# A change to a kernel

A Trainium2 kernel in Tile. Each change is traced through the code before it is run; then its result is given, and at the end why.

## The inputs

From the reference program:

~~~python
D_MODEL = 1024
BATCH = 1
SEQ = 256
DEPTH = 2
GRID_W = 64
Q_BLOCK = 128
EPS = 1e-6
A_HEADS = 8
A_KV_HEADS = 2
A_GROUP = A_HEADS // A_KV_HEADS
A_HEAD_DIM = 64
AXIAL_THETA = 10000.0
B_HEADS = 8
B_QK_DIM = 32
B_V_DIM = 2 * B_QK_DIM
B_ROT_DIM = B_QK_DIM // 4
ROPE_THETA = 500000.0
C_HEADS = 8
C_Q_RANK = 384
C_KV_RANK = 256
C_NOPE_DIM = 64
C_ROPE_DIM = 32
C_V_DIM = 64
MLA_THETA = 10000.0
N_BRANCH = 3
BRANCH_W = 512
D_FF = 4 * D_MODEL
A_Q_W = A_HEADS * A_HEAD_DIM
A_KV_W = A_KV_HEADS * A_HEAD_DIM
B_QK_W = B_HEADS * 2 * B_QK_DIM
B_V_W = B_HEADS * B_V_DIM
GATE_W = N_BRANCH * D_MODEL
IN_SIZES = (A_Q_W, A_KV_W, A_KV_W, B_QK_W, B_QK_W, B_V_W, C_Q_RANK, C_KV_RANK, C_ROPE_DIM, GATE_W)
IN_COLS = A_Q_W + 2 * A_KV_W + 2 * B_QK_W + B_V_W + C_Q_RANK + C_KV_RANK + C_ROPE_DIM + GATE_W
D_POOL = D_MODEL // 2
POOL_WINDOWS = (2, 4, 8, 16)
N_POOL_GROUPS = len(POOL_WINDOWS)
POOL_GROUP = D_POOL // N_POOL_GROUPS
D_ATTN = D_MODEL // 2
HEAD_DIM = 64
TOP_K = 2
def setup_inputs(seed=0):
    out = dict(first_inputs(seed))
    for name, value in second_inputs(seed + 1).items():
        if name != "x":
            out[name + "_2"] = value
    return out
def setup_inputs(seed=0):
    import zlib
    import numpy as np
    out = dict(_drawn_inputs(seed))
    spreads = {}
    factors = {'a_q_norm': 8.0, 'a_k_norm': 8.0, 'b_subln': 3.457, 'c_q_norm': 8.0, 'c_kv_norm': 8.0}
    for name, (base, spread) in spreads.items():
        noise = np.random.default_rng([zlib.crc32(name.encode()), seed]).standard_normal(out[name].shape)
        drawn = base * np.exp(spread * noise) if base else spread * noise
        out[name] = __import__('jax').numpy.asarray(drawn.astype(out[name].dtype))
    for name, factor in factors.items():
        out[name] = (out[name] * factor).astype(out[name].dtype)
    return out
~~~

## The kernel

This version passes the check below. Parts that the changes do not touch are left out, as marked.

~~~python
import math
import numpy as np
import concourse.bass as bass
import concourse.tile as tile
from concourse import mybir
from concourse.bass import ds
F32 = mybir.dt.float32
F32R = mybir.dt.float32r
I32 = mybir.dt.int32
AF = mybir.ActivationFunctionType
OP = mybir.AluOpType
AX = mybir.AxisListType
PSUM = bass.MemoryType.PSUM
# ... lines 14 to 21 stand in the diff
    spec = []
    for l in range(DEPTH):
        spec += [(f"ln1{l}", 8), (f"ln2{l}", 8), (f"aq{l}", 1), (f"ak{l}", 1), (f"sub{l}", 1),
                 (f"cq{l}", 3), (f"ckv{l}", 2), (f"mix{l}", 8), (f"ffn{l}", 8), (f"pool{l}", 4),
                 (f"attn{l}", 4), (f"lam{l}", 128)]
    spec += [("final", 8)]
    for name, w in spec:
        cols[name] = (at, w)
        at += w
    return cols, at
VCOL, VW = _vector_layout()
def _pack_vectors(i):
    v = np.zeros((128, VW), np.float32)
    def put(name, a):
        c, w = VCOL[name]
        v[:, c:c + w] = a
# ... lines 38 to 41 left out
    for l in range(DEPTH):
        put(f"ln1{l}", fm(i["ln1_g"][l]))
        put(f"ln2{l}", fm(i["ln2_g"][l]))
        put(f"aq{l}", twice(i["a_q_norm"][l]))
        put(f"ak{l}", twice(i["a_k_norm"][l]))
        put(f"sub{l}", twice(i["b_subln"][l]))
        put(f"cq{l}", fm(i["c_q_norm"][l]))
        put(f"ckv{l}", fm(i["c_kv_norm"][l]))
        put(f"mix{l}", fm(i["norm_mix_2"][l]))
        put(f"ffn{l}", fm(i["norm_ffn_2"][l]))
        put(f"pool{l}", fm(i["pool_scale_2"][l]))
        put(f"attn{l}", fm(i["attn_gain_2"][l]))
        put(f"lam{l}", np.broadcast_to(np.asarray(i["b_lambda"][l]).reshape(1, 128), (128, 128)))
    put("final", fm(i["final_g"]))
    return v
TABLES = [[("ident", 128)],
# ... lines 58 to 65 stand in the diff
    for _n, _w in _set:
        TCOL[_n] = (_g, _at, _w)
        _at += _w
TSTART.append(_at)
def _angles(pos, dim, theta):
    inv = np.float32(theta) ** (-np.arange(0, dim, 2, dtype=np.float32) / np.float32(dim))
    return pos.astype(np.float32)[:, None] * inv[None, :].astype(np.float32)
def _shape_tables():
    t = np.zeros((128, TSTART[-1]), np.float32)
    def put(name, a, rows=slice(0, 128)):
        _, c, w = TCOL[name]
        t[rows, c:c + w] = a
# ... lines 78 to 89 left out
    ha, hb, hc = (np.zeros((128, c, n), np.float32) for c, n in ((5, 10), (4, 8), (5, 2)))
# ... lines 91 to 99 left out
    for name, f in (("cos", np.cos), ("sin", np.sin)):
        a = np.concatenate([f(row).T, f(row).T, f(col).T, f(col).T])
        put(name + "_a", np.concatenate([a, a]))
        b = np.zeros((32, S), np.float32) + (1.0 if name == "cos" else 0.0)
        b[:8] = np.concatenate([f(b_ang).T, f(b_ang).T])
        put(name + "_b", np.concatenate([b] * 4))
        put(name + "_c", np.concatenate([f(c_ang).T, f(c_ang).T]), slice(64, 96))
    d = pos[:, None] - pos[None, :]
    n = sum((d >= 0) & (d <= w) & (d % dil == 0) for w, dil in ((128, 1), (512, 4), (2048, 16)))
    m = np.where(n > 0, np.log(np.maximum(n, 1).astype(np.float32)), np.float32(-1e30)).astype(np.float32)
# ... lines 110 to 121 stand in the diff
class _Kernel:
    def __init__(self, tc, I, out, dbg=None):
        self.tc, self.nc, self.I, self.out = tc, tc.nc, I, out
        self.dbg = dbg or {}
# ... lines 126 to 128 left out
    def split(self, hi, lo, raw):
        self.nc.scalar.copy(out=hi, in_=raw)
        self.nc.vector.tensor_tensor(out=lo, in0=raw, in1=hi.bitcast(F32), op=OP.subtract)
    def parts(self, kc, n, m=2):
# ... lines 133 to 135 left out
    def weights(self, src, kc, n, swap=False):
        w, kp = self.parts(kc, n, 2 if kc % 2 == 0 else 3)
        for m, (hi, lo) in enumerate(w):
            raw = self.wraw.tile([128, kp, n], F32, name="raw")
# ... lines 140 to 156 left out
    def mm3(self, out, w, x, start, stop, **kw):
        (wh, wl), (xh, xl) = w, x
        mm = self.nc.tensor.matmul
        mm(out, lhsT=wh, rhs=xh, start=start, stop=False, **kw)
        mm(out, lhsT=wh, rhs=xl, start=False, stop=False, **kw)
        mm(out, lhsT=wl, rhs=xh, start=False, stop=stop, **kw)
# ... lines 163 to 166 left out
        ps = self.pmm.tile([128, 2, S], F32, name="mm")
# ... lines 168 to 173 left out
        ps = self.pmm.tile([128, 2, 256], F32, name="mm")
# ... lines 175 to 180 left out
    def bank(self, shape=(128, 2, S)):
        return self.patt.tile(list(shape), F32, name="att")
# ... lines 183 to 185 left out
    def tab(self, name):
        g, c, w = TCOL[name]
        c -= TSTART[g]
        return self.tabs[g][:, c:c + w]
    def load_tables(self, g, pool):
        n = TSTART[g + 1] - TSTART[g]
        self.tabs[g] = pool.tile([128, n], F32, name=f"tabs{g}", tag="tabs")
        self.nc.scalar.dma_start(self.tabs[g], self.I["tables"][:, TSTART[g]:TSTART[g + 1]])
    def rsqrt(self, a, name):
        v = self.nc.vector
        shape = list(a.shape)
# ... lines 197 to 200 left out
        v.tensor_single_scalar(i, a.bitcast(I32), 1, op=OP.logical_shift_right)
        v.tensor_scalar(y.bitcast(I32), i, -1.0, MAGIC, op0=OP.mult, op1=OP.add)
        v.tensor_scalar(h, a, -0.5, None, op0=OP.mult)
        for _ in range(3):
            v.tensor_tensor(out=t, in0=y, in1=y, op=OP.mult)
            v.tensor_tensor(out=t, in0=t, in1=h, op=OP.mult)
            v.scalar_tensor_tensor(out=y, in0=t, scalar=1.5, in1=y, op0=OP.add, op1=OP.mult)
        return y
    def spread(self, r, tag, dst=None):
        ps = self.bank((128, 2, 128))
        for t in range(2):
            self.nc.tensor.transpose(ps[:, t, :], r[:, t:t + 1].to_broadcast([128, 128]), self.tab("ident"))
        dst = dst if dst is not None else self.act.tile([128, S], F32, name=tag)
        self.nc.scalar.copy(out=dst, in_=ps.rearrange("p a b -> p (a b)"))
# ... lines 215 to 221 stand in the diff
                nc.tensor.matmul(ps[:, t:t + 1], lhsT=acc[:, k, 128 * t:128 * t + 128], rhs=self.ones,
                                 start=(k == 0), stop=(k == j - 1))
        a = self.small.tile([128, 2], F32, name=name + "a")
        nc.vector.tensor_scalar(a, ps, 1.0 / n, EPS, op0=OP.mult, op1=OP.add)
        return self.rsqrt(a, name)
    def norm_split(self, x, gain, tag):
# ... lines 228 to 230 left out
        acc = self.tmp.tile([128, 2, S], F32, name="acc", tag="pn")
        for k in range(0, NCK, 2):
            sq = self.tmp.tile([128, 2, S], F32, name="sq2", tag="z")
            dst = acc if k == 0 else sq
# ... lines 235 to 246 left out
    def rotate(self, u, rot, cos, sin, p0=0, p1=128, m=128):
        nc = self.nc
        n = u.shape[1]
        for c in range(0, n, 2):
# ... lines 251 to 254 left out
            cb = cos[p0:p1, None, :].to_broadcast([p1 - p0, w, S])
# ... lines 256 to 260 left out
    def group_rms(self, u, heads, n, groups, name):
# ... lines 262 to 264 left out
        ps = self.bank((n, S))
        for c in range(ch):
            sq = self.tmp.tile([128, S], F32, name="sq")
# ... lines 268 to 270 left out
        nc.scalar.copy(out=ss, in_=ps)
        pt = self.bank((128, 2, n))
        for t in range(2):
            nc.tensor.transpose(pt[:, t, :], ss[:, 128 * t:128 * t + 128], self.tab("ident")[:n, :n])
# ... lines 275 to 279 left out
    def weave(self, *lists):
        order = sorted(((i + 0.5) / len(ts), n, i) for n, ts in enumerate(lists) for i in range(len(ts)))
        for _, n, i in order:
# ... lines 283 to 285 left out
        m = self.small.tile([128, 2], F32, name="mx")
# ... lines 287 to 302 left out
    def transpose_probs(self, p):
        nc = self.nc
        ps = self.bank()
# ... lines 306 to 309 left out
        pt = self.tmp.tile([128, 2, S], F32, name="pt", bufs=2)
        nc.scalar.copy(out=pt, in_=ps)
# ... lines 312 to 324 left out
        nc, I, act, tmp, small = self.nc, self.I, self.act, self.tmp, self.small
# ... lines 326 to 328 left out
        ident = self.tab("ident")
# ... lines 330 to 338 left out
        ps = self.pair(self.wcols(w_in, C_AK, 256), h, NCK, 0)
# ... lines 340 to 351 left out
        ps = self.bank((128, 2, 128))
# ... lines 353 to 356 left out
        ps = self.bank((128, 2, 128))
        for t in range(2):
            nc.tensor.transpose(ps[:, t, :], avT[:, 128 * t:128 * t + 128], ident)
        nc.scalar.copy(out=av, in_=ps)
# ... lines 361 to 366 left out
            raw = self.wraw.tile([128, kp, 160], F32, name="raw")
# ... lines 368 to 373 left out
        ps = self.pmm.tile([128, 2, S], F32, name="mm")
# ... lines 375 to 379 left out
        y, th, parts, c_h = {0: aq}, {}, {}, {}
# ... lines 381 to 416 left out
                ps = self.pmm.tile([128, 2, S], F32, name="mm")
# ... lines 418 to 427 left out
            raw = self.wraw.tile([128, 2, 512], F32, name="raw")
# ... lines 429 to 435 left out
                ps = self.pmm.tile([128, 2, S], F32, name="mm")
# ... lines 437 to 440 left out
            ps = self.pmm.tile([128, 2, 256], F32, name="mm")
# ... lines 442 to 506 left out
                th[n] = act.tile([128, NCK, S], F32, name="th", bufs=2)
# ... lines 508 to 515 left out
                yh = act.tile([128, 4, S], F32R, name="yh", tag="ch")
                yl = act.tile([128, 4, S], F32R, name="yl", tag="clo")
# ... lines 518 to 564 left out
        def up(j):
            ps = self.pair(self.wcols(I["w_ff1"][l], 256 * j, 256), h, NCK, 0)
            a = tmp.tile([128, 2, S], F32, name="fa", tag="rt")
            nc.scalar.activation(a, ps, AF.Relu)
            f2 = tmp.tile([128, 2, S], F32, name="f2", tag="p", bufs=3)
            nc.vector.tensor_tensor(out=f2, in0=a, in1=ps, op=OP.mult)
            fh = tmp.tile([128, 2, S], F32R, name="fh", tag="pt")
            fl = tmp.tile([128, 2, S], F32R, name="fl", tag="pn")
            self.split(fh, fl, f2)
            f[j] = (fh, fl)
            return self.wrows(I["w_ff2"][l], 256 * j, 256)
# ... lines 576 to 583 left out
        acc = [self.pmm.tile([128, 2, S], F32, name="mm") if i < n_mm else self.bank() for i in range(4)]
# ... lines 585 to 603 left out
        acc = self.tmp.tile([128, 2, S], F32, name="acc", tag="pn")
# ... lines 605 to 644 left out
        acc = self.tmp.tile([128, 2, S], F32, name="acc", tag="pn")
# ... lines 646 to 655 left out
    def dilated_head(self, out, q, k, v):
        nc, tmp, small = self.nc, self.tmp, self.small
        ps = self.bank((128, 384))
# ... lines 659 to 661 left out
        nc.vector.scalar_tensor_tensor(out=p, in0=ps, scalar=64 ** -0.5, in1=self.tab("mult"),
                                       op0=OP.mult, op1=OP.add)
        m = small.tile([128, 2], F32, name="mx")
# ... lines 665 to 675 left out
        ps = self.bank((128, 384))
        for i in range(3):
            nc.tensor.transpose(ps[:, 128 * i:128 * i + 128], p[:, 128 * i:128 * i + 128], self.tab("ident"))
        pt = tmp.tile([128, 384], F32, name="dpt", tag="pt")
        nc.scalar.copy(out=pt, in_=ps)
        nc.tensor.matmul(out, lhsT=v(0), rhs=pt[:, 0:256], start=True, stop=False)
        nc.tensor.matmul(out[:, 128:256], lhsT=v(1), rhs=pt[:, 256:384], start=False, stop=True)
    def second_mixer(self, l):
        nc, I, act, x = self.nc, self.I, self.act, self.x
# ... lines 685 to 690 left out
        yh = act.tile([128, NCK, S], F32R, name="y2h", tag="th", bufs=2)
        yl = act.tile([128, NCK, S], F32R, name="y2l", tag="th", bufs=2)
# ... lines 693 to 696 left out
        def heads(c):
            ps = self.bank((128, S))
            for b in range(2):
                hb = slice(64 * b, 64 * b + 64)
# ... lines 701 to 723 left out
    def dense_ffn(self, l):
        nc, I, act, x, tmp = self.nc, self.I, self.act, self.x, self.tmp
        h, r, rb = self.norm_split(x, self.vec(f"ffn{l}"), "n2")
        f = {}
        def up(j):
            pg = self.pair(self.wcols(I["ffn_wg_2"][0], 256 * j, 256), h, NCK, 0)
            g = tmp.tile([128, 2, S], F32, name="sg", tag="rt")
            nc.vector.tensor_tensor(out=g, in0=pg, in1=self.b2(rb), op=OP.mult)
            t = tmp.tile([128, 2, S], F32, name="st", tag="z")
            nc.scalar.activation(t, g, AF.Tanh, scale=0.5)
            nc.vector.scalar_tensor_tensor(out=g, in0=t, scalar=1.0, in1=g, op0=OP.add, op1=OP.mult)
            pu = self.pair(self.wcols(I["ffn_wu_2"][0], 256 * j, 256), h, NCK, 0)
            f2 = tmp.tile([128, 2, S], F32, name="f2", tag="p", bufs=3)
            nc.vector.tensor_tensor(out=f2, in0=g, in1=pu, op=OP.mult)
            fh = tmp.tile([128, 2, S], F32R, name="fh", tag="pt")
            fl = tmp.tile([128, 2, S], F32R, name="fl", tag="pn")
            self.split(fh, fl, f2)
            f[j] = (fh, fl)
            return self.wrows(I["ffn_wd_2"][0], 256 * j, 256)
        def add(j, ps):
            c = slice(2 * j, 2 * j + 2)
            z = tmp.tile([128, 2, S], F32, name="z")
            nc.vector.scalar_tensor_tensor(out=z, in0=ps, scalar=0.5, in1=self.b2(rb), op0=OP.mult, op1=OP.mult)
# ... lines 747 to 757 stand in the diff
        for k in range(0, NCK, 2):
            sq = acc if k == 0 else self.tmp.tile([128, 2, S], F32, name="sq2", tag="z")
# ... lines 760 to 776 stand in the diff
        big = [128, 2, 8, 8]
        def ranks(a, shape, lower):
# ... lines 779 to 798 stand in the diff
        mm(ps[:, 1, :], lhsT=tri, rhs=mask[:, 1, :], start=True, stop=False)
# ... lines 800 to 832 stand in the diff
            ps = ps.rearrange("p a b -> p (a b)")
            if src is xg:
                nc.scalar.activation(hh[:, t, c], ps, AF.Copy, scale=r[:, t:t + 1])
# ... lines 836 to 904 stand in the diff
                src = I[w][0][e, 512 * half:512 * half + 512, c].rearrange("o (k p) c -> p (o k) c", p=128)
                nc.sync.dma_start(raw[:, :, 256 * i:256 * i + 256], src)
            for m in range(2):
                hi = self.wsp.tile([128, 2, 512], F32R, name="hi")
# ... lines 909 to 1004 stand in the diff
                dst = self.y[:, t, 512 * d:512 * d + 512]
                nc.vector.scalar_tensor_tensor(out=dst, in0=ps, scalar=self.gate[:, t, j:j + 1], in1=dst,
                                               op0=OP.mult, op1=OP.add)
    def spilled(self, j):
        nc, I = self.nc, self.I
        mm = nc.tensor.matmul
# ... lines 1011 to 1037 stand in the diff
                    src = I[w][0][e, 512 * half:512 * half + 512, c].rearrange("o (k p) c -> p (o k) c", p=128)
                    nc.sync.dma_start(raw[:, :, 256 * i:256 * i + 256], src)
# ... lines 1040 to 1047 stand in the diff
            nc.scalar.copy(out=th, in_=pt)
            raw = self.wraw.tile([128, 2, D], F32, name="raw")
# ... lines 1050 to 1104 stand in the diff
        nc.vector.tensor_scalar(a, ss, 1.0 / D, EPS, op0=OP.mult, op1=OP.add)
        r = self.rsqrt(a, "ln")
        for t in range(2):
            nc.vector.scalar_tensor_tensor(out=self.y[:, t, :], in0=self.y[:, t, :], scalar=r[:, t:t + 1],
                                           in1=fg, op0=OP.mult, op1=OP.mult)
            nc.sync.dma_start(self.out[0, 128 * t:128 * t + 128, :], self.y[:, t, :])
# ... lines 1111 to 1134 stand in the diff
            nc.scalar.dma_start(self.vecs, I["vectors"])
            self.tabs = {}
            self.load_tables(0, const)
# ... lines 1138 to 1144 stand in the diff
                        tc.tile_pool(name="pmm", bufs=2, space=PSUM) as self.pmm, \
                        tc.tile_pool(name="patt", bufs=6, space=PSUM) as self.patt:
                    self.load_tables(1, self.act)
                    steps = [("x0", lambda: self.first_layer(0)), ("x1", lambda: self.first_layer(1)),
                             ("b1", self.final_norm_first), (None, lambda: self.load_tables(2, self.act)),
# ... lines 1150 to 1177 left out
~~~

## The check

Each version is built for the chip and then run in the instruction-level simulator with its race detector on. The run must end, and the outputs must be finite and agree with the reference within bounds. A version can fail by a data race, a semaphore race, a deadlock, NaN or inf, wrong values, a read of memory that it has not written, or a refusal by the build. The simulator fills memory that was never written with NaN and refuses most reads of bytes that still belong to an earlier tile. Tile gives a tile its slot at its first write; tiles of one tag take their slots in the order in which the code first writes them, while other ready work may be reordered; a deadlock over slots is found when the kernel is built.

## Change 1, to the kernel above

~~~diff
--- before.py
+++ after.py
@@ -14,8 +14,11 @@
 S, D, DEPTH, EPS = 256, 1024, 2, 1e-6
 NCK = D // 128
 MAGIC = 1597463007.0
+PRIO = 1000
 N_EXP, D_FFE = 8, 3584
-CAPS = (192, 192, 128, 128, 128, 128, 128, 128)
+CAPS = (192, 192, 128, 128, 128, 128, 64, 64)
+SPILL = (0, 1, 2, 6)
+PHASES = ((0, 7), (1, 6), (2,), (3,), (4,), (5,))
 C_AQ, C_AK, C_BQ, C_BK, C_BV, C_CQ, C_CKV, C_G = 0, 512, 768, 1280, 1792, 2304, 2688, 2976
 def _vector_layout():
     cols, at = {}, 0
@@ -58,8 +61,8 @@
           [("heads_a", 50), ("heads_b", 32), ("heads_c", 10), ("rot_a", 128), ("rot_b", 128), ("rot_c", 128), ("cos_a", 256), ("sin_a", 256), ("cos_b", 256),
            ("sin_b", 256), ("cos_c", 256), ("sin_c", 256)],
           [("mult", 384), ("cnt", 64)],
-          [("tri", 128), ("ones", 128), ("slots", 256), ("pairs", 256), ("lower", 64), ("iota8", 8), ("caps", 8),
-           ("spill", 64)]]
+          [("tri", 128), ("ones", 128), ("lower", 64), ("iota8", 8), ("caps", 8)],
+          [("slots", 192)]]
 TCOL, TSTART, _at = {}, [], 0
 for _g, _set in enumerate(TABLES):
     TSTART.append(_at)
@@ -110,12 +113,10 @@
     put("mult", np.concatenate([m[:128, :128], m[128:]], axis=1))
     put("tri", np.triu(np.ones((128, 128), np.float32), 1))
     put("ones", 1.0)
-    put("slots", np.concatenate([np.arange(192), np.arange(128, 192)])[None, :].astype(np.float32))
-    put("pairs", np.concatenate([np.arange(128), np.arange(128)])[None, :].astype(np.float32))
+    put("slots", np.arange(192, dtype=np.float32)[None, :])
     put("lower", np.tril(np.ones((8, 8), np.float32), -1).reshape(1, 64))
     put("iota8", np.arange(8, dtype=np.float32)[None, :])
     put("caps", np.asarray(CAPS, np.float32)[None, :])
-    put("spill", np.arange(64, dtype=np.float32)[None, :])
     cnt = [1.0 / np.minimum(np.arange(16) + 1, w) for w in (2, 4, 8, 16)]
     put("cnt", np.concatenate(cnt)[None, :].astype(np.float32))
     return t
@@ -215,7 +216,7 @@
         return dst
     def token_r(self, acc, n, name, pool=None):
         nc = self.nc
-        ps = pool.tile([128, 2], F32, name="tr") if pool else self.bank((128, 2))
+        ps = pool.tile([128, 2], F32, name="pm") if pool else self.bank((128, 2))
         j = acc.shape[1]
         for t in range(2):
             for k in range(j):
@@ -747,11 +748,13 @@
             nc.vector.tensor_tensor(out=x[:, c], in0=x[:, c], in1=z, op=OP.add)
         self.wide([lambda j=j: up(j) for j in range(11)], lambda k: (f[k // 2][0][:, k % 2], f[k // 2][1][:, k % 2]),
                   add)
+    def mbank(self, shape):
+        return self.pm.tile(list(shape), F32, name="pm")
     def route(self):
-        nc, I, moe, small, x = self.nc, self.I, self.moe, self.small, self.x
+        nc, I, moe, tmp, small, x = self.nc, self.I, self.moe, self.moe_x, self.small, self.x
         ident = self.tab("ident")
         gain = self.vec("ffn1")
-        wr = moe.tile([128, NCK, N_EXP], F32, name="wr")
+        wr = tmp.tile([128, NCK, N_EXP], F32, name="wr")
         nc.scalar.dma_start(wr, I["w_router_2"][0].rearrange("(k p) e -> p k e", p=128))
         xg = self.moe_x.tile([128, NCK, S], F32, name="xg")
         acc = self.moe_x.tile([128, 2, S], F32, name="acc")
@@ -760,17 +763,17 @@
             nc.scalar.activation(sq, x[:, k:k + 2, :], AF.Square)
             if k:
                 nc.vector.tensor_tensor(out=acc, in0=acc, in1=sq, op=OP.add)
-        lg = self.ptr.tile([8, S], F32, name="tr")
+        lg = self.mbank((8, S))
         for k in range(NCK):
             nc.scalar.activation(xg[:, k, :], x[:, k, :], AF.Copy, scale=gain[:, k:k + 1])
             nc.tensor.matmul(lg, lhsT=wr[:, k, :], rhs=xg[:, k, :], start=(k == 0), stop=(k == NCK - 1))
-        lgs = small.tile([8, S], F32, name="lgs", bufs=1)
+        lgs = tmp.tile([8, S], F32, name="lgs")
         nc.scalar.copy(out=lgs, in_=lg)
-        r = self.token_r(acc, D, "ln", self.ptr)
-        lt = self.ptr.tile([128, 2, 8], F32, name="tr")
+        r = self.token_r(acc, D, "ln", self.pm)
+        lt = self.mbank((128, 2, 8))
         for t in range(2):
             nc.tensor.transpose(lt[:, t, :], lgs[:, 128 * t:128 * t + 128], ident[:8, :8])
-        L = moe.tile([128, 2, 8], F32, name="L")
+        L = tmp.tile([128, 2, 8], F32, name="L")
         for t in range(2):
             nc.vector.tensor_scalar(L[:, t, :], lt[:, t, :], r[:, t:t + 1], None, op0=OP.mult)
         v = nc.vector
@@ -779,20 +782,20 @@
             n = len(shape)
             row = (a[:, :, None, :] if n == 4 else a[:, None, :]).to_broadcast(shape)
             col = (a[:, :, :, None] if n == 4 else a[:, :, None]).to_broadcast(shape)
-            gt = moe.tile(shape, F32, name=f"gt{n}")
-            eq = moe.tile(shape, F32, name=f"eq{n}")
+            gt = tmp.tile(shape, F32, name=f"gt{n}")
+            eq = tmp.tile(shape, F32, name=f"eq{n}")
             v.tensor_tensor(out=gt, in0=row, in1=col, op=OP.is_gt)
             v.tensor_tensor(out=eq, in0=row, in1=col, op=OP.is_equal)
             v.tensor_tensor(out=eq, in0=eq, in1=lower, op=OP.mult)
             v.tensor_tensor(out=gt, in0=gt, in1=eq, op=OP.add)
-            out = moe.tile(shape[:-1], F32, name=f"rank{n}")
+            out = tmp.tile(shape[:-1], F32, name=f"rank{n}")
             v.tensor_reduce(out=out, in_=gt, axis=AX.X, op=OP.add)
             return out
         lower = self.tab("lower").rearrange("p (e j) -> p e j", e=8)
         rk = ranks(L, big, lower[:, None, :, :].to_broadcast(big))
-        mask = moe.tile([128, 2, 8], F32, name="mask")
+        mask = tmp.tile([128, 2, 8], F32, name="mask")
         v.tensor_scalar(mask, rk, 2.0, None, op0=OP.is_lt)
-        ps = self.ptr.tile([128, 3, 8], F32, name="tr")
+        ps = self.mbank((128, 3, 8))
         mm = nc.tensor.matmul
         tri, ones = self.tab("tri"), self.tab("ones")
         mm(ps[:, 0, :], lhsT=tri, rhs=mask[:, 0, :], start=True, stop=True)
@@ -800,33 +803,34 @@
         mm(ps[:, 1, :], lhsT=ones, rhs=mask[:, 0, :], start=False, stop=True)
         mm(ps[:, 2, :], lhsT=ones, rhs=mask[:, 0, :], start=True, stop=False)
         mm(ps[:, 2, :], lhsT=ones, rhs=mask[:, 1, :], start=False, stop=True)
-        pc = moe.tile([128, 3, 8], F32, name="pc")
+        pc = tmp.tile([128, 3, 8], F32, name="pc")
         v.tensor_copy(pc, ps)
         place = ranks(pc[:, 2, :], [128, 8, 8], lower)
-        oh = moe.tile([128, 8, 8], F32, name="order")
+        oh = tmp.tile([128, 8, 8], F32, name="order")
         v.tensor_tensor(out=oh, in0=place[:, None, :].to_broadcast([128, 8, 8]),
                         in1=self.tab("iota8")[:, :, None].to_broadcast([128, 8, 8]), op=OP.is_equal)
         def by_place(a, name, n=2):
-            m = moe.tile([128, n, 8, 8], F32, name="bp", tag=f"bp{n}", bufs=2)
+            m = tmp.tile([128, n, 8, 8], F32, name="bp", tag=f"bp{n}", bufs=2)
             v.tensor_tensor(out=m, in0=a[:, :, None, :].to_broadcast([128, n, 8, 8]),
                             in1=oh[:, None, :, :].to_broadcast([128, n, 8, 8]), op=OP.mult)
-            out = moe.tile([128, n, 8], F32, name=name)
+            out = (moe if name in ("keyp", "gatep") else tmp).tile([128, n, 8], F32, name=name)
             v.tensor_reduce(out=out, in_=m, axis=AX.X, op=OP.add)
             return out
         ids = by_place(self.tab("iota8")[:, None, :], "ids", 1)
-        idi = moe.tile([128, 8], I32, name="idi")
+        idi = tmp.tile([128, 8], I32, name="idi")
         v.tensor_copy(idi, ids[:, 0, :])
         self.expert = [nc.sync.value_load(idi[0:1, j:j + 1], min_val=0, max_val=N_EXP - 1) for j in range(N_EXP)]
-        key = moe.tile([128, 2, 8], F32, name="key")
+        key = tmp.tile([128, 2, 8], F32, name="key")
         v.scalar_tensor_tensor(out=key, in0=mask, scalar=-4096.0, in1=pc[:, 0:2, :], op0=OP.mult, op1=OP.add)
         v.tensor_scalar(key, key, 4096.0, None, op0=OP.add)
         self.key = by_place(key, "keyp")
         hh = moe.tile([128, 2, D], F32R, name="htm")
         hl = moe.tile([128, 2, D], F32R, name="ltm")
-        y = moe.tile([128, 2, D], F32, name="ytm")
+        y = x.rearrange("p (t k) c -> p t (k c)", t=2)
+        rows = []
         for src, j in [(xg, j) for j in range(4)] + [(x, j) for j in range(4)]:
             t, k0 = j // 2, 4 * (j % 2)
-            ps = self.ptr.tile([128, 4, 128], F32, name="tr")
+            ps = self.mbank((128, 4, 128))
             for k in range(4):
                 nc.tensor.transpose(ps[:, k, :], src[:, k0 + k, 128 * t:128 * t + 128], ident)
             c = slice(128 * k0, 128 * k0 + 512)
@@ -836,69 +840,72 @@
                 v.scalar_tensor_tensor(out=hl[:, t, c], in0=ps, scalar=r[:, t:t + 1],
                                        in1=hh[:, t, c].bitcast(F32), op0=OP.mult, op1=OP.subtract)
             else:
-                nc.scalar.copy(out=y[:, t, c], in_=ps)
+                rows.append((y[:, t, c], ps))
+        for dst, ps in rows:
+            nc.scalar.copy(out=dst, in_=ps)
         self.h, self.y = (hh, hl), y
-        mx = moe.tile([128, 2], F32, name="gmx")
+        mx = tmp.tile([128, 2], F32, name="gmx")
         v.tensor_reduce(out=mx, in_=L, axis=AX.X, op=OP.max)
-        g = moe.tile([128, 2, 8], F32, name="gate")
+        g = tmp.tile([128, 2, 8], F32, name="gate")
         v.tensor_tensor(out=g, in0=L, in1=mx[:, :, None].to_broadcast([128, 2, 8]), op=OP.subtract)
         nc.scalar.activation(g, g, AF.Exp)
         v.tensor_tensor(out=g, in0=g, in1=mask, op=OP.mult)
         v.tensor_reduce(out=mx, in_=g, axis=AX.X, op=OP.add)
         v.reciprocal(mx, mx)
         v.tensor_tensor(out=g, in0=g, in1=mx[:, :, None].to_broadcast([128, 2, 8]), op=OP.mult)
-        v.tensor_scalar(g, g, 0.5, None, op0=OP.mult)
         self.gate = by_place(g, "gatep")
         load = by_place(pc[:, 2:3, :], "loadp", 1)
-        over = moe.tile([128, 8], F32, name="over")
+        over = tmp.tile([128, 8], F32, name="over")
         v.tensor_tensor(out=over, in0=load[:, 0, :], in1=self.tab("caps"), op=OP.is_gt)
-        ov = moe.tile([128, 1], F32, name="ov")
+        ov = tmp.tile([128, 1], F32, name="ov")
         v.tensor_reduce(out=ov, in_=over, axis=AX.X, op=OP.max)
         self.over = moe.tile([128, 1], I32, name="ovi")
         v.tensor_copy(self.over, ov)
-    def one_hot(self, j):
+    def one_hot(self, js):
         v = self.nc.vector
         o = self.mwork.tile([128, 2, 256], F32R, name="onehot", bufs=1)
-        for t in range(2):
-            if CAPS[j] > 128:
-                v.tensor_scalar(o[:, t, :], self.tab("slots"), self.key[:, t, j:j + 1], None, op0=OP.is_equal)
-            else:
-                for a in range(2):
-                    c = slice(128 * a, 128 * a + 128)
-                    v.tensor_scalar(o[:, t, c], self.tab("pairs")[:, c], self.key[:, t, j + a:j + a + 1], None,
-                                    op0=OP.is_equal)
+        at = 0
+        for j in js:
+            for first, n in {192: ((0, 192), (128, 64)), 128: ((0, 128),), 64: ((0, 64), (0, 64))}[CAPS[j]]:
+                for t in range(2):
+                    v.tensor_scalar(o[:, t, at:at + n], self.tab("slots")[:, first:first + n],
+                                    self.key[:, t, j:j + 1], None, op0=OP.is_equal)
+                at += n
         return o
-    def gather(self, j, o):
-        nc = self.nc
-        two = CAPS[j] > 128
-        g = self.mxg.tile([128, NCK, 448 if two else 512], F32R, name="xe")
-        if two:
-            nc.vector.memset(g[:, :, 256:320].bitcast(F32), 0.0)
+    def gather(self, js, o):
+        nc = self.nc
+        cap = CAPS[js[0]]
+        g = self.mxg.tile([128, NCK, {192: 448, 128: 512, 64: 384}[cap]], F32R, name="xe")
+        for z in {192: (256,), 128: (), 64: (0, 192)}[cap]:
+            nc.vector.memset(g[:, :, z:z + 64].bitcast(F32), 0.0)
         for k in range(NCK):
-            ps = self.ptr.tile([128, 2, 256], F32, name="tr")
+            ps = self.mbank((128, 2, 256))
             for a in range(2):
                 for t in range(2):
                     nc.tensor.matmul(ps[:, a, :], lhsT=self.h[a][:, t, 128 * k:128 * k + 128], rhs=o[:, t, :],
                                      start=(t == 0), stop=(t == 1))
-            if two:
-                nc.scalar.copy(out=g[:, k, 0:256].rearrange("p (a c) -> p a c", a=2), in_=ps[:, :, 0:128])
-                nc.scalar.copy(out=g[:, k, 320:448].rearrange("p (a c) -> p a c", a=2), in_=ps[:, :, 128:192])
-            else:
-                nc.scalar.copy(out=g[:, k, :].rearrange("p (a c) -> p a c", a=2), in_=ps)
-        return g
+            def take(d0, n, s0):
+                nc.scalar.copy(out=g[:, k, d0:d0 + 2 * n].rearrange("p (a c) -> p a c", a=2), in_=ps[:, :, s0:s0 + n])
+            for d0, n, s0 in {192: ((0, 128, 0), (320, 64, 128)), 128: ((0, 256, 0),),
+                              64: ((64, 64, 0), (256, 64, 128))}[cap]:
+                take(d0, n, s0)
+        full = lambda h, l: (lambda k: (g[:, k, h:h + 128], g[:, k, l:l + 128]))
+        packed = lambda z: (lambda k: (g[:, k, z + 64:z + 192], g[:, k, z:z + 128]))
+        return {192: [full(0, 128), packed(256)], 128: [full(0, 256), full(128, 384)],
+                64: [packed(0), packed(192)]}[cap]
     def slots_to_tokens(self, o, a):
         nc = self.nc
-        ps = self.ptr.tile([128, S], F32, name="tr")
+        ps = self.mbank((128, S))
         for t in range(2):
             nc.tensor.transpose(ps[:, 128 * t:128 * t + 128], o[:, t, 128 * a:128 * a + 128].bitcast(F32),
                                 self.tab("ident"))
-        ot = self.mwork.tile([128, S], F32R, name="oht", bufs=4)
+        ot = self.mwork.tile([128, S], F32R, name="oht", bufs=6)
         nc.scalar.copy(out=ot, in_=ps)
         return ot
-    def expert_weights(self, j, g):
+    def gate_up(self, j, g):
         nc, I = self.nc, self.I
         e, c = ds(self.expert[j], 1), slice(256 * g, 256 * g + 256)
-        gu, dn = [], []
+        gu = []
         for half in range(2):
             raw = self.wraw.tile([128, 4, 512], F32, name="raw")
             for i, w in enumerate(("moe_wg_2", "moe_wu_2")):
@@ -909,96 +916,89 @@
                 lo = self.wsp.tile([128, 2, 512], F32R, name="lo")
                 self.split(hi, lo, raw[:, 2 * m:2 * m + 2, :])
                 gu.append((hi, lo))
+        return gu
+    def down_rows(self, j, g):
+        nc, I = self.nc, self.I
+        e, c = ds(self.expert[j], 1), slice(256 * g, 256 * g + 256)
         raw = self.wraw.tile([128, 2, D], F32, name="raw")
         nc.sync.dma_start(raw, I["moe_wd_2"][0][e, c, :].rearrange("o (k p) d -> p (o k) d", p=128))
+        dn = []
         for m in range(2):
             hi = self.wsp.tile([128, D], F32R, name="hi")
             lo = self.wsp.tile([128, D], F32R, name="lo")
             self.split(hi, lo, raw[:, m, :])
             dn.append((hi, lo))
-        return gu, dn
-    def silu_mul(self, gp, up, n, tag):
-        nc = self.nc
-        th = self.mwork.tile([n, 256], F32, name="th" + tag)
-        nc.scalar.activation(th, gp, AF.Tanh, scale=0.5)
-        nc.vector.scalar_tensor_tensor(out=th, in0=th, scalar=1.0, in1=gp, op0=OP.add, op1=OP.mult)
+        return dn
+    def silu_mul(self, gp, up, n):
+        nc = self.nc
+        th = self.mwork.tile([n, 256], F32, name="th", bufs=4)
+        nc.scalar.activation(th, gp, AF.Silu)
         nc.vector.tensor_tensor(out=th, in0=th, in1=up, op=OP.mult)
         return th
-    def run_expert(self, j, xa, xb):
+    def up(self, u, gu):
         nc = self.nc
         mm = nc.tensor.matmul
-        y = [self.py.tile([128, 2, 512], F32, name="y") for _ in range(2 if xb else 1)]
-        n_g = D_FFE // 256
-        def up(g):
-            gu, dn = self.expert_weights(j, g)
-            pa = self.pgu.tile([128, 512], F32, name="gu")
-            for k in range(NCK):
-                wh, wl = (t[:, k % 2, :] for t in gu[k // 2])
-                ah, al = xa(k)
-                mm(pa, lhsT=ah, rhs=wh, start=(k == 0), stop=False)
-                mm(pa, lhsT=al, rhs=wh, start=False, stop=False)
-                mm(pa, lhsT=ah, rhs=wl, start=False, stop=(k == NCK - 1))
-            ha = self.silu_mul(pa[:, 0:256], pa[:, 256:512], 128, "a")
-            hb = None
-            if xb:
-                pb = self.pgu.tile([128, 512], F32, name="gu")
-                for k in range(NCK):
-                    wh, wl = (t[:, k % 2, :] for t in gu[k // 2])
-                    bh, bl = xb(k)
-                    mm(pb, lhsT=bh, rhs=wh, start=(k == 0), stop=False)
-                    mm(pb, lhsT=bl, rhs=wl, start=False, stop=(k == NCK - 1))
-                cb = self.mwork.tile([64, 512], F32, name="cb")
-                nc.scalar.copy(out=cb, in_=pb[64:128])
-                nc.vector.tensor_tensor(out=cb, in0=pb[0:64], in1=cb, op=OP.add)
-                hb = self.silu_mul(cb[:, 0:256], cb[:, 256:512], 64, "b")
-            return ha, hb, dn
-        def down(g, ha, hb, dn):
-            ident = self.tab("ident")
-            pt = self.ptr.tile([128, 2, 256], F32, name="tr")
+        ps = self.mbank((128, 512))
+        for k in range(NCK):
+            wh, wl = (t[:, k % 2, :] for t in gu[k // 2])
+            a, b = u["x"](k)
+            if u["packed"]:
+                mm(ps, lhsT=a, rhs=wh, start=(k == 0), stop=False)
+                mm(ps, lhsT=b, rhs=wl, start=False, stop=(k == NCK - 1))
+            else:
+                mm(ps, lhsT=a, rhs=wh, start=(k == 0), stop=False)
+                mm(ps, lhsT=b, rhs=wh, start=False, stop=False)
+                mm(ps, lhsT=a, rhs=wl, start=False, stop=(k == NCK - 1))
+        with self.tc.high_priority(PRIO):
+            if u["packed"]:
+                c = self.mwork.tile([64, 512], F32, name="cb")
+                nc.scalar.copy(out=c, in_=ps[64:128])
+                nc.vector.tensor_tensor(out=c, in0=ps[0:64], in1=c, op=OP.add)
+                return self.silu_mul(c[:, 0:256], c[:, 256:512], 64)
+            return self.silu_mul(ps[:, 0:256], ps[:, 256:512], 128)
+    def turn(self, u, h):
+        nc = self.nc
+        with self.tc.high_priority(PRIO):
+            n = 64 if u["packed"] else 128
+            pt = self.mbank((128, 2, n))
             for k in range(2):
-                nc.tensor.transpose(pt[:, k, 0:128], ha[:, 128 * k:128 * k + 128], ident)
+                nc.tensor.transpose(pt[:, k, :], h[:, 128 * k:128 * k + 128], self.tab("ident")[:n, :n])
+            if u["packed"]:
+                self.hb.append(self.hb.pop(0))
+                t = self.hb[-1]
+                self.split(t[:, :, 64:128], t[:, :, 128:192], pt)
+                return lambda k: (t[:, k, 64:192], t[:, k, 0:128])
             th = self.mwork.tile([128, 2, 128], F32R, name="hth")
             tl = self.mwork.tile([128, 2, 128], F32R, name="htl")
-            self.split(th, tl, pt[:, :, 0:128])
-            if xb:
-                pt = self.ptr.tile([128, 2, 64], F32, name="tr")
-                for k in range(2):
-                    nc.tensor.transpose(pt[:, k, :], hb[:, 128 * k:128 * k + 128], ident[:64, :64])
-                tb = self.hb[g % 2]
-                self.split(tb[:, :, 64:128], tb[:, :, 128:192], pt)
-            for k in range(2):
-                wh, wl = dn[k]
-                for d in range(2):
-                    c = slice(512 * d, 512 * d + 512)
-                    st = dict(start=(g == 0 and k == 0), stop=False)
-                    sp = dict(start=False, stop=(g == n_g - 1 and k == 1))
-                    mm(y[0][:, d, :], lhsT=th[:, k, :], rhs=wh[:, c], **st)
-                    mm(y[0][:, d, :], lhsT=tl[:, k, :], rhs=wh[:, c], start=False, stop=False)
-                    mm(y[0][:, d, :], lhsT=th[:, k, :], rhs=wl[:, c], **sp)
-                    if xb:
-                        mm(y[1][:, d, :], lhsT=tb[:, k, 64:192], rhs=wh[:, c], **st)
-                        mm(y[1][:, d, :], lhsT=tb[:, k, 0:128], rhs=wl[:, c], **sp)
-        last = None
-        for g in range(n_g):
-            cur = up(g)
-            yield None
-            if last:
-                down(g - 1, *last)
-            last = cur
-        down(n_g - 1, *last)
-        yield y
-    def scatter(self, j, y, ots):
+            self.split(th, tl, pt)
+            return lambda k: (th[:, k, :], tl[:, k, :])
+    def down(self, u, t, dn, g):
+        mm = self.nc.tensor.matmul
+        if g == 0:
+            u["y"] = [self.mbank((128, 512)) for _ in range(2)]
+        for k in range(2):
+            wh, wl = dn[k]
+            a, b = t(k)
+            first, last = g == 0 and k == 0, g == D_FFE // 256 - 1 and k == 1
+            for d in range(2):
+                c, y = slice(512 * d, 512 * d + 512), u["y"][d]
+                mm(y, lhsT=a, rhs=wh[:, c], start=first, stop=False)
+                if u["packed"]:
+                    mm(y, lhsT=b, rhs=wl[:, c], start=False, stop=last)
+                else:
+                    mm(y, lhsT=b, rhs=wh[:, c], start=False, stop=False)
+                    mm(y, lhsT=a, rhs=wl[:, c], start=False, stop=last)
+    def scatter(self, j, units):
         nc = self.nc
         for d in range(2):
-            parts = []
-            for p in y:
-                yh = self.mwork.tile([128, 512], F32R, name="ysh")
-                yl = self.mwork.tile([128, 512], F32R, name="ysl")
-                self.split(yh, yl, p[:, d, :])
-                parts.append((yh, yl))
+            terms = []
+            for u in units:
+                yh = self.mwork.tile([128, 512], F32R, name="ysh", bufs=2)
+                yl = self.mwork.tile([128, 512], F32R, name="ysl", bufs=2)
+                self.split(yh, yl, u["y"][d])
+                terms += [(u["ot"], yh), (u["ot"], yl)]
             for t in range(2):
-                ps = self.ptr.tile([128, 512], F32, name="tr")
-                terms = [(ot, q) for ot, pr in zip(ots, parts) for q in pr]
+                ps = self.mbank((128, 512))
                 for i, (ot, q) in enumerate(terms):
                     nc.tensor.matmul(ps, lhsT=ot[:, 128 * t:128 * t + 128], rhs=q, start=(i == 0),
                                      stop=(i == len(terms) - 1))
@@ -1011,27 +1011,27 @@
         v = nc.vector
         ident = self.tab("ident")
         o = self.mwork.tile([128, 2, 64], F32, name="so", tag="onehot", bufs=1)
-        ot = self.mwork.tile([64, S], F32, name="sot", tag="oht", bufs=4)
+        ot = self.mwork.tile([64, S], F32, name="sot", tag="oht", bufs=6)
         kj = self.small.tile([128, 2], F32, name="mx")
         v.tensor_scalar(kj, self.key[:, :, j], -float(CAPS[j]), None, op0=OP.add)
-        ps = self.ptr.tile([64, S], F32, name="tr")
-        for t in range(2):
-            v.tensor_scalar(o[:, t, :], self.tab("spill"), kj[:, t:t + 1], None, op0=OP.is_equal)
+        ps = self.mbank((64, S))
+        for t in range(2):
+            v.tensor_scalar(o[:, t, :], self.tab("slots")[:, :64], kj[:, t:t + 1], None, op0=OP.is_equal)
             nc.tensor.transpose(ps[:, 128 * t:128 * t + 128], o[:, t, :], ident)
         nc.scalar.copy(out=ot, in_=ps)
         xe = self.mxg.tile([128, NCK, 64], F32, name="sx", tag="xe")
         for k in range(NCK):
-            ps = self.ptr.tile([128, 64], F32, name="tr")
+            ps = self.mbank((128, 64))
             for i in range(4):
                 mm(ps, lhsT=self.h[i // 2][:, i % 2, 128 * k:128 * k + 128].bitcast(F32), rhs=o[:, i % 2, :],
                    start=(i == 0), stop=(i == 3))
             nc.scalar.copy(out=xe[:, k, :], in_=ps)
-        y = self.py.tile([64, 2, 512], F32, name="y")
+        y = [self.mbank((64, 512)) for _ in range(2)]
         n_g = D_FFE // 256
         e = ds(self.expert[j], 1)
         for g in range(n_g):
             c = slice(256 * g, 256 * g + 256)
-            pa = self.pgu.tile([64, 512], F32, name="gu")
+            pa = self.mbank((64, 512))
             for half in range(2):
                 raw = self.wraw.tile([128, 4, 512], F32, name="raw")
                 for i, w in enumerate(("moe_wg_2", "moe_wu_2")):
@@ -1040,8 +1040,8 @@
                 for k in range(4):
                     mm(pa, lhsT=xe[:, 4 * half + k, :], rhs=raw[:, k, :], start=(half == 0 and k == 0),
                        stop=(half == 1 and k == 3))
-            h = self.silu_mul(pa[:, 0:256], pa[:, 256:512], 64, "b")
-            pt = self.ptr.tile([128, 2, 64], F32, name="tr")
+            h = self.silu_mul(pa[:, 0:256], pa[:, 256:512], 64)
+            pt = self.mbank((128, 2, 64))
             for k in range(2):
                 nc.tensor.transpose(pt[:, k, :], h[:, 128 * k:128 * k + 128], ident[:64, :64])
             th = self.mwork.tile([128, 2, 64], F32, name="sth", tag="hth")
@@ -1050,55 +1050,70 @@
             nc.sync.dma_start(raw, I["moe_wd_2"][0][e, c, :].rearrange("o (k p) d -> p (o k) d", p=128))
             for k in range(2):
                 for d in range(2):
-                    mm(y[:, d, :], lhsT=th[:, k, :], rhs=raw[:, k, 512 * d:512 * d + 512],
+                    mm(y[d], lhsT=th[:, k, :], rhs=raw[:, k, 512 * d:512 * d + 512],
                        start=(g == 0 and k == 0), stop=(g == n_g - 1 and k == 1))
         for d in range(2):
-            ys = self.mwork.tile([64, 512], F32, name="sy", tag="ysh")
-            nc.scalar.copy(out=ys, in_=y[:, d, :])
+            ys = self.mwork.tile([64, 512], F32, name="sy", tag="ysh", bufs=2)
+            nc.scalar.copy(out=ys, in_=y[d])
             for t in range(2):
-                ps = self.ptr.tile([128, 512], F32, name="tr")
+                ps = self.mbank((128, 512))
                 mm(ps, lhsT=ot[:, 128 * t:128 * t + 128], rhs=ys, start=True, stop=True)
                 dst = self.y[:, t, 512 * d:512 * d + 512]
                 v.scalar_tensor_tensor(out=dst, in0=ps, scalar=self.gate[:, t, j:j + 1], in1=dst,
                                        op0=OP.mult, op1=OP.add)
     def experts(self):
         nc = self.nc
-        self.hb = [self.moe.tile([128, 2, 192], F32R, name=f"hb{i}") for i in range(2)]
+        self.hb = [self.moe.tile([128, 2, 192], F32R, name=f"hb{i}") for i in range(3)]
         for t in self.hb:
             nc.vector.memset(t[:, :, 0:64].bitcast(F32), 0.0)
-        ready, pending = {}, []
-        def prepare(j):
-            o = self.one_hot(j)
-            g = self.gather(j, o)
-            if CAPS[j] > 128:
-                ready[j] = (lambda k: (g[:, k, 0:128], g[:, k, 128:256]),
-                            lambda k: (g[:, k, 320:448], g[:, k, 256:384]),
-                            [self.slots_to_tokens(o, a) for a in range(2)])
-            else:
-                for a in range(2):
-                    c = 128 * a
-                    ready[j + a] = (lambda k, c=c: (g[:, k, c:c + 128], g[:, k, 256 + c:256 + c + 128]), None,
-                                    [self.slots_to_tokens(o, a)])
+        units = {}
+        def prepare(*js):
+            o = self.one_hot(js)
+            for a, x in enumerate(self.gather(js, o)):
+                j = js[min(a, len(js) - 1)]
+                units.setdefault(j, []).append(dict(
+                    j=j, x=x, ot=self.slots_to_tokens(o, a),
+                    packed=CAPS[j] == 64 or (CAPS[j] == 192 and a == 1)))
         prepare(0)
-        for j in range(N_EXP):
-            xa, xb, ots = ready[j]
-            for g, got in enumerate(self.run_expert(j, xa, xb)):
-                if g == 1 and pending:
-                    self.scatter(*pending.pop())
-                if g == 6 and j + 1 < N_EXP and j + 1 not in ready:
-                    prepare(j + 1)
-            pending.append((j, got, ots))
-        self.scatter(*pending.pop())
+        prepare(6, 7)
+        later = {(0, 6): (1,), (1, 3): (2, 3), (2, 8): (4, 5)}
+        n_g = D_FFE // 256
+        turning, downing, dn = None, None, None
+        def second(u, g, t):
+            nonlocal dn
+            mine = units[u["j"]]
+            if u is mine[0]:
+                dn = self.down_rows(u["j"], g)
+            self.down(u, t, dn, g)
+            if g == n_g - 1 and u is mine[-1]:
+                self.scatter(u["j"], mine)
+        for p, js in enumerate(PHASES):
+            for g in range(n_g):
+                if (p, g) == (4, 0):
+                    self.fg = self.moe.tile([128, D], F32, name="fg")
+                    fin = self.I["final_norm_2"]
+                    nc.scalar.dma_start(self.fg, bass.AP(tensor=fin.tensor, offset=fin.offset, ap=[[0, 128], [1, D]]))
+                if (p, g) in later:
+                    prepare(*later[p, g])
+                for j in js:
+                    gu = self.gate_up(j, g)
+                    for u in units[j]:
+                        h = self.up(u, gu)
+                        t = turning and (*turning[:2], self.turn(turning[0], turning[2]))
+                        if downing:
+                            second(*downing)
+                        turning, downing = (u, g, h), t
+        t = self.turn(turning[0], turning[2])
+        second(*downing)
+        second(*turning[:2], t)
     def finish(self):
         nc = self.nc
-        fg = self.mxg.tile([128, D], F32, name="fg", tag="xe")
-        fin = self.I["final_norm_2"]
-        nc.scalar.dma_start(fg, bass.AP(tensor=fin.tensor, offset=fin.offset, ap=[[0, 128], [1, D]]))
+        fg = self.fg
         ss = self.small.tile([128, 2], F32, name="mx")
         sd = self.small.tile([128, 2, 2], F32, name="fs")
         for t in range(2):
             for d in range(2):
-                sq = self.mwork.tile([128, 512], F32, name="fsq", tag="ysh")
+                sq = self.mwork.tile([128, 512], F32, name="fsq", tag="ysh", bufs=2)
                 nc.scalar.activation(sq, self.y[:, t, 512 * d:512 * d + 512], AF.Square, accum_out=sd[:, t, d:d + 1])
         nc.vector.tensor_tensor(out=ss, in0=sd[:, :, 0], in1=sd[:, :, 1], op=OP.add)
         a = self.small.tile([128, 2], F32, name="mb")
@@ -1111,24 +1126,24 @@
     def mixture(self):
         tc, nc, I = self.tc, self.nc, self.I
         with tc.tile_pool(name="moe", bufs=1) as self.moe, \
+                tc.tile_pool(name="msmall", bufs=2) as self.small, \
                 tc.tile_pool(name="mwork", bufs=2) as self.mwork, \
-                tc.tile_pool(name="mxg", bufs=2) as self.mxg, \
-                tc.tile_pool(name="ptr", bufs=2, space=PSUM) as self.ptr, \
-                tc.tile_pool(name="pgu", bufs=2, space=PSUM) as self.pgu, \
-                tc.tile_pool(name="py", bufs=2, space=PSUM) as self.py:
-            self.load_tables(3, self.moe)
+                tc.tile_pool(name="mxg", bufs=3) as self.mxg, \
+                tc.tile_pool(name="pm", bufs=8, space=PSUM) as self.pm:
+            self.load_tables(4, self.moe)
             with tc.tile_pool(name="moe_x", bufs=1) as self.moe_x, tc.tile_pool(name="mtmp", bufs=2) as self.tmp:
+                self.load_tables(3, self.moe_x)
                 self.route()
             with tc.tile_pool(name="mraw", bufs=4) as self.wraw, tc.tile_pool(name="mwsp", bufs=8) as self.wsp:
                 self.experts()
                 flag = nc.values_load(self.over[0:1, 0:1], min_val=0, max_val=1)
                 with tc.If(flag > 0):
-                    for j in range(3):
+                    for j in SPILL:
                         self.spilled(j)
                 self.finish()
     def build(self, stop=None, start=None):
         tc, nc, I = self.tc, self.nc, self.I
-        with tc.tile_pool(name="const", bufs=1) as const, tc.tile_pool(name="small", bufs=4) as self.small:
+        with tc.tile_pool(name="const", bufs=1) as const:
             self.x = const.tile([128, NCK, S], F32, name="xT")
             nc.sync.dma_start(self.x, I["xT"].rearrange("(k p) t -> p k t", p=128))
             self.vecs = const.tile([128, VW], F32, name="vecs")
@@ -1138,7 +1153,8 @@
             self.ones = const.tile([128, 1], F32, name="ones")
             nc.vector.memset(self.ones, 1.0)
             if start != "moe":
-                with tc.tile_pool(name="wraw", bufs=5) as self.wraw, \
+                with tc.tile_pool(name="small", bufs=4) as self.small, \
+                        tc.tile_pool(name="wraw", bufs=5) as self.wraw, \
                         tc.tile_pool(name="wsp", bufs=6) as self.wsp, \
                         tc.tile_pool(name="act", bufs=1) as self.act, \
                         tc.tile_pool(name="tmp", bufs=2) as self.tmp, \
~~~

### Trace

1. Hunks in order.
- Constants: `CAPS` ends 64, 64; `SPILL`, `PHASES`, `PRIO` are new.
- Tables: set 3 shrinks, set 4 is `slots` (192 columns).
- `token_r`, `mbank`: all mixture PSUM tiles take tag `pm`, 8 slots.
- `route`: scratch, `idi` included, moves to `moe_x`; `y` becomes a view of `x`; its copies are deferred; the 0.5 on the gate goes.
- `one_hot`, `gather`: layouts for caps 192, 128, 64; `oht` 6 slots.
- `gate_up`, `down_rows`, `up`, `turn`, `down`, `scatter` replace `run_expert`; `AF.Silu`; `th` 4 slots.
- `spilled`: `pm` banks, `slots[:, :64]`.
- `experts`: three `hb`, three-stage pipeline, `fg` in `moe`.
- Pools: `msmall` bufs 2, `mxg` bufs 3, `small` closes before the mixture.

2. Does `y` overwrite `x` too early? `y[:, 0, 0:512]` is `x[:, 0:2, :]`, read by the transposes of j=0 (k 0..3, t=0) and j=2 (t=1). The copies `for dst, ps in rows` are written after all four trips on `x`, and Tile orders writes after earlier reads of one tile. Four `pm` slots of 8 are held meanwhile. The Square and `xg` reads of `x` come earlier still. Closed by the deferred loop.

3. Moved names. `self.key`, `self.gate` (`keyp`, `gatep`) and `ovi` stay in `moe`. `tri`, `ones`, `lower`, `iota8`, `caps` are read only in `route`; `slots` is loaded into `moe` before it. `idi` is read by the eight `value_load` calls inside `route`, and its release depends on those accessors before `mraw` reuses the bytes.

4. Layouts. `one_hot((6, 7))`: columns 0:64 and 64:128 hold slots 0..63 of place 6, 128:256 the same for place 7; all 256 are written. `take(64, 64, 0)` fills `g[64:192]` with hi then lo, `take(256, 64, 128)` fills `g[256:384]`; memsets zero 0:64 and 192:256. `packed(0)` gives a=[hi|lo], b=[0|hi]; `ps[0:64] + ps[64:128]` is hi·wh + lo·wh + hi·wl. Cap 192: 192+64 columns, `packed(256)` reads 320:448 and 256:384, zero at 256:320. Cap 128: `full(0, 256)`, `full(128, 384)` against `take(0, 256, 0)`. The doubled one-hot in `ot` adds both halves of a packed `y`. Every byte read has a writer.

5. Scale. The old form (tanh(g/2)+1)·g is 2·silu(g), undone by the removed 0.5; `AF.Silu` is silu itself and is listed in the Trainium skill, "ScalarE: Activation LUTs". The VectorE multiply has one PSUM input and follows the Silu through `th`, so the bank is not shared at once.

6. Overflow. There are 512 assignments, sorted by falling load, so place j holds at most 512/(j+1), capped at 256: 256, 256, 170, 128, 102, 85, 73, 64. Only places 0, 1, 2, 6 can pass their caps, by 64, 64, 42, 9; `SPILL` names those, each with 64 slots.

7. Pipeline by hand. Steps: up(0a,0); up(0b,0), turn(0a,0); up(7,0), turn(0b,0), down(0a,0); up(0a,1), turn(7,0), down(0b,0). Downs run 0a, 0b, 7 in turn, so `dn`, reloaded at `u is mine[0]`, matches. A turn result is read one step later, after the next turn: `hth` needs 2 slots and has 2; `hb` rotates over 3; `th` needs 2 of 4. The tail turns (5,13), then downs (5,12) and (5,13).

8. Can `pm` deadlock? Phase 0 holds 6 `y` banks. `up`'s bank is freed by `silu_mul`, or for a packed unit by the copy and the add before it, `pt` by `split`, and the gather at (0,6) frees each bank by its copies, so two spare slots suffice. At the boundary: up(1a,0), turn(7,13), down(0b,13), scatter(0), whose splits free `y`; scatter(7) follows one step later; only then does down(1a,0) write new `y` tiles. The count never exceeds 8. Each `y` tile has its own bank, so no `start` clears another group's bits.

9. Other tags. `xe`: g0, g67, g1 at (0,6) are 3 of 3; at (1,3) g0 is finished; at (2,8) g67 and g1 are. `oht`: 0a, 0b, 6, 7, 1a, 1b are 6 of 6; at (1,3) three were scattered, giving 5. `hi`/`lo`: 4 for `gu` plus 2 for `dn`, of 8. `ysh`: two units, 2 slots. The tile lines of `rsqrt` (197 to 200) are left out, so their tags under `msmall` bufs 2 cannot be counted.

10. SBUF during `experts`, bytes per partition, small tiles padded to 32.
- `const`: 8192 + 1440 (VW=360) + 512 + 32 = 10176.
- `moe`: 768 + 64 + 64 + 16384 + 32 + 4608 + 4096 = 26016.
- `mwork`: 2048 + 6144 + 4096 + 4096 (`cb`) + 4096 (`hth`, `htl`) + 8192 = 28672.
- `mxg`: 3 × 16384 = 49152. `mraw`: 32768. `mwsp`: 16 × 4096 = 65536.
The sum is 212320. `msmall` adds `lna`, `mx`, `fs`, `mb` at 64 each, 212576, and at most four `rsqrt` tags, 212832. The Trainium skill, "SBUF — State Buffer", gives about 208 KiB usable, 212992 bytes. The total fits by 160 bytes against a figure stated as approximate. The `route` phase swaps 98304 bytes for a far smaller `moe_x`.

11. Weighing. No printed line gives a certain fault. The first possible one is a refusal for space, with almost no margin; next a slot deadlock in the unseen `rsqrt` tiles. The riskiest new access is the write of `y` over `x`, closed by `for dst, ps in rows` standing after all transposes. The version is expected to pass, with a refusal at build as the main alternative.

Verdict before the run: it passes the check (chance of passing: 60 in 100).

### Result

The version passed the check.

## Why change 1 passed

A near version deadlocked:

~~~text
DeadlockException: Deadlock detected!
Tile sx_26345 (needed by I-26334, BassTileConditionalBlock from kernel.py::1138) is waiting for a slot of tag 'xe' of pool 'mxg' (bufs=3); only 1 of that tag's slots is held (by fg_23979), but this control-flow block can't start until as many are free as its body uses.
If the tiles on a line above must be live at the same time, raise bufs= for their tag or give some of them another tag.
  line 1188, in kernel: with tile.TileContext(nc) as tc:
~~~

From that version to this one:

~~~diff
--- before.py
+++ after.py
@@ -62,5 +62,6 @@
            ("sin_b", 256), ("cos_c", 256), ("sin_c", 256)],
           [("mult", 384), ("cnt", 64)],
-          [("tri", 128), ("ones", 128), ("slots", 192), ("lower", 64), ("iota8", 8), ("caps", 8)]]
+          [("tri", 128), ("ones", 128), ("lower", 64), ("iota8", 8), ("caps", 8)],
+          [("slots", 192)]]
 TCOL, TSTART, _at = {}, [], 0
 for _g, _set in enumerate(TABLES):
@@ -767,5 +768,5 @@
             nc.scalar.activation(xg[:, k, :], x[:, k, :], AF.Copy, scale=gain[:, k:k + 1])
             nc.tensor.matmul(lg, lhsT=wr[:, k, :], rhs=xg[:, k, :], start=(k == 0), stop=(k == NCK - 1))
-        lgs = small.tile([8, S], F32, name="lgs", bufs=1)
+        lgs = tmp.tile([8, S], F32, name="lgs")
         nc.scalar.copy(out=lgs, in_=lg)
         r = self.token_r(acc, D, "ln", self.pm)
@@ -1090,5 +1091,5 @@
             for g in range(n_g):
                 if (p, g) == (4, 0):
-                    self.fg = self.mxg.tile([128, D], F32, name="fg", tag="xe")
+                    self.fg = self.moe.tile([128, D], F32, name="fg")
                     fin = self.I["final_norm_2"]
                     nc.scalar.dma_start(self.fg, bass.AP(tensor=fin.tensor, offset=fin.offset, ap=[[0, 128], [1, D]]))
@@ -1130,6 +1131,7 @@
                 tc.tile_pool(name="mxg", bufs=3) as self.mxg, \
                 tc.tile_pool(name="pm", bufs=8, space=PSUM) as self.pm:
-            self.load_tables(3, self.moe)
+            self.load_tables(4, self.moe)
             with tc.tile_pool(name="moe_x", bufs=1) as self.moe_x, tc.tile_pool(name="mtmp", bufs=2) as self.tmp:
+                self.load_tables(3, self.moe_x)
                 self.route()
             with tc.tile_pool(name="mraw", bufs=4) as self.wraw, tc.tile_pool(name="mwsp", bufs=8) as self.wsp:
~~~

The tightest place is the `xe` tag at `with tc.If(flag > 0):`. The rule comes from the message: a control-flow block cannot start until as many slots are free as its body uses. The body calls `spilled` for the four entries of `SPILL`, and each call takes `sx` with `tag="xe"` from `mxg`, which has 3 slots.

The near version has `self.fg = self.mxg.tile([128, D], F32, name="fg", tag="xe")`. Its DMA writes the tile at `(p, g) == (4, 0)`, before the block, and its only reader is in `finish`, after the block. So `fg_23979` holds one slot and two are free. The block `I-26334` waits for a slot for `sx_26345`, and `fg` is released only by `finish`, behind that block. The message does not print the need, but two free slots failed and three passed, so it is all three.

`self.fg = self.moe.tile([128, D], F32, name="fg")` closes this. The load stays early but uses its own tag, and every gathered `xe` tile has had its last read, in `up`, before the block.

The kernel before the change also tagged `fg` with `xe`. There the DMA stood inside `finish`, so the slot was taken only after the block.

On a chip. No chip run of this version is shown, and a pass in the simulator leaves that open.

The trace in hindsight. Steps 7 to 10 carried the forecast, and their counts hold on recount: `xe` 3 of 3, `oht` 6 of 6, SBUF 212320 bytes before `msmall`.

The trace missed the deciding place. Step 9 counted `xe` only through `experts` and never at `tc.If`. `fg` in `moe` appears only as an entry in step 1 and as 4096 bytes in step 10.

Step 9's `rsqrt` remark and step 10's "at most four `rsqrt` tags" rested on left-out lines, and step 10's padding to 32 bytes was assumed. The pass settles both doubts of step 11: the build found space, and `msmall` with 2 slots did not deadlock.

To carry over. When a tile's first write moves ahead of a `tc.If` block while its reader stays behind it, check whether the block's body allocates from the same tag, and count the slots of that tag that are free at the block's entry.
